# A change to a kernel

A Trainium2 kernel in raw Bass. Each change is traced through the code before it is run; then its result is given, and at the end why.

## The inputs

From the reference program:

~~~python
D_MODEL = 1024
BATCH = 1
SEQ = 1024
DEPTH = 2
DEC_BATCH = 1
DEC_SEQ = 64
PAST_LEN = 256
CHUNK = 64
HEAD_DIM = 64
ROPE_THETA = 10000.0
LN_EPS = 1e-5
D_FF = 4 * D_MODEL
A_WIDTH = D_MODEL // 2
A_GROUPS = 8
A_GROUP_DIM = A_WIDTH // A_GROUPS
A_CHUNK = 128
B_HEADS = (D_MODEL // 2) // HEAD_DIM
B_KV_HEADS = 2
B_GROUP = B_HEADS // B_KV_HEADS
B_WINDOW = 128
B_WIN_CHUNKS = B_WINDOW // CHUNK
C_HEADS = D_MODEL // HEAD_DIM
C_KV_HEADS = 4
C_GROUP = C_HEADS // C_KV_HEADS
IDX_HEADS = 4
IDX_DIM = 64
TOPK_MAX = 256
ATTN_QBLOCK = 128
N_EVEN = (DEPTH + 1) // 2
N_ODD = DEPTH // 2
ALPHA = (2.0 * DEPTH) ** 0.25
BETA = (8.0 * DEPTH) ** -0.25
B_Q = B_HEADS * HEAD_DIM
B_KV = B_KV_HEADS * HEAD_DIM
AB_IN = 2 * A_WIDTH + B_Q + 2 * B_KV
AB_OUT = A_WIDTH + B_Q
AB_SPLITS = (A_WIDTH, 2 * A_WIDTH, 2 * A_WIDTH + B_Q, 2 * A_WIDTH + B_Q + B_KV)
C_Q = C_HEADS * HEAD_DIM
C_KV = C_KV_HEADS * HEAD_DIM
C_QI = IDX_HEADS * IDX_DIM
C_OUT = C_Q
_drawn_inputs = setup_inputs
def setup_inputs(seed: int = 0) -> dict:
    key = jax.random.key(seed)
    ks = jax.random.split(key, 24)
    nrm = lambda k, shape, scale: jax.random.normal(k, shape, jnp.float32) * scale
    b_cache = min(B_WINDOW, PAST_LEN)
    return {
        "x_prompt": nrm(ks[0], (BATCH, SEQ, D_MODEL), 1.0),
        "x_sample": nrm(ks[1], (DEC_BATCH, DEC_SEQ, D_MODEL), 1.0),
        "cache_b_k": nrm(ks[2], (N_EVEN, DEC_BATCH, b_cache, B_KV_HEADS, HEAD_DIM), 1.0),
        "cache_b_v": nrm(ks[3], (N_EVEN, DEC_BATCH, b_cache, B_KV_HEADS, HEAD_DIM), 1.0),
        "cache_c_k": nrm(ks[4], (N_ODD, DEC_BATCH, PAST_LEN, C_KV_HEADS, HEAD_DIM), 1.0),
        "cache_c_v": nrm(ks[5], (N_ODD, DEC_BATCH, PAST_LEN, C_KV_HEADS, HEAD_DIM), 1.0),
        "cache_c_idx": nrm(ks[6], (N_ODD, DEC_BATCH, PAST_LEN, IDX_DIM), 1.0),
        "ab_w_in": nrm(ks[7], (N_EVEN, D_MODEL, AB_IN), D_MODEL ** -0.5),
        "a_ln_g": 1.0 + nrm(ks[8], (N_EVEN, A_WIDTH), 0.01),
        "a_ln_b": nrm(ks[9], (N_EVEN, A_WIDTH), 0.01),
        "a_ws": nrm(ks[10], (N_EVEN, A_GROUPS, A_CHUNK, A_CHUNK), A_CHUNK ** -0.5),
        "a_bs": 1.0 + nrm(ks[11], (N_EVEN, A_GROUPS, A_CHUNK), 0.01),
        "b_sinks": nrm(ks[12], (N_EVEN, B_HEADS), 0.5),
        "ab_w_out": nrm(ks[13], (N_EVEN, AB_OUT, D_MODEL), BETA * AB_OUT ** -0.5),
        "c_w_in": nrm(ks[14], (N_ODD, D_MODEL, C_IN), D_MODEL ** -0.5),
        "c_w_out": nrm(ks[15], (N_ODD, C_OUT, D_MODEL), BETA * C_OUT ** -0.5),
        "ln1_g": 1.0 + nrm(ks[16], (DEPTH, D_MODEL), 0.01),
        "ln1_b": nrm(ks[17], (DEPTH, D_MODEL), 0.01),
        "ln2_g": 1.0 + nrm(ks[18], (DEPTH, D_MODEL), 0.01),
        "ln2_b": nrm(ks[19], (DEPTH, D_MODEL), 0.01),
        "ff_w1": nrm(ks[20], (DEPTH, D_MODEL, D_FF), D_MODEL ** -0.5),
        "ff_w2": nrm(ks[21], (DEPTH, D_FF, D_MODEL), BETA * D_FF ** -0.5),
    }
def setup_inputs(seed=0):
    import zlib
    import numpy as np
    out = dict(_drawn_inputs(seed))
    spreads = {}
    factors = {'a_ln_g': 5.936,
     'a_ln_b': 5.743,
     'a_bs': 8.0,
     'b_sinks': 8.0,
     'ln1_g': 3.422,
     'ln1_b': 3.203,
     'ln2_g': 3.463,
     'ln2_b': 3.395,
     'cache_c_v': 2.927}
    for name, (base, spread) in spreads.items():
        noise = np.random.default_rng([zlib.crc32(name.encode()), seed]).standard_normal(out[name].shape)
        drawn = base * np.exp(spread * noise) if base else spread * noise
        out[name] = __import__('jax').numpy.asarray(drawn.astype(out[name].dtype))
    for name, factor in factors.items():
        out[name] = (out[name] * factor).astype(out[name].dtype)
    return out
~~~

## The kernel

This version passes the check below. Parts that the changes do not touch are left out, as marked.

~~~python
from contextlib import ExitStack
from functools import partial
import numpy as np
import concourse.bass as bass
from concourse import mybir
ALU = mybir.AluOpType
ACT = mybir.ActivationFunctionType
F32 = mybir.dt.float32
F32R = mybir.dt.float32r
I32 = mybir.dt.int32
P = 128
D = 1024
KT = D // P
SEQ = 1024
DEC = 64
# ... lines 16 to 18 left out
SAMPLE = NP_TILES
# ... lines 20 to 35 left out
C_HEADS = 16
C_KV = 4
IDX_HEADS = 4
C_Q = C_HEADS * HD
C_KVW = C_KV * HD
C_QI = IDX_HEADS * HD
C_IN = C_Q + 2 * C_KVW + C_QI + HD + IDX_HEADS
TOPK = 256
TOPK_SAMPLE = min(TOPK, (PAST + DEC) // 4)
COLS = 512
QUARTER = KT // 4
W_SLOTS = 5
FC = 256
N_FC = D_FF // FC
FT = FC // P
MASKED = -1e30
BARRED = -3.0e38
TAKEN = -3.3e38
LARGE = 3.0e38
LEAST_NORMAL = 2.0 ** -126
IDX_COL = C_Q + 2 * C_KVW
IDX_W = C_QI + HD + IDX_HEADS
C_ORDER = [0, 1, SAMPLE, 7, 6, 5, 4, 3, 2]
UNRANKED = 2
C_RANKED = C_ORDER[UNRANKED:]
KEY_SLOTS = NT + 2
OWN = NT + 1
def rows(t):
    return P if t < SAMPLE else DEC
def nkeys(t):
    return (t + 1) * P if t < SAMPLE else PAST + DEC
def key0(t):
# ... lines 68 to 74 stand in the diff
IDX_WIDTH = [max(nkeys(t) for t in C_RANKED[n::RING]) for n in range(RING)]
rows_of_slot = lambda sl: DEC if sl == OWN else P
LAST_TWO = [[t] for t in range(NT - 2)] + [range(NT - 2, NT)]
KEY_QUADS = [range(s0, min(s0 + 4, KEY_SLOTS)) for s0 in range(0, KEY_SLOTS, 4)]
def tok(t):
    return t * P, t * P + rows(t)
RANGES = [(0, 384), (384, 768), (768, TOK)]
class Room:
    def __init__(self, nc, tag, at, end=None):
        self.nc, self.tag, self.at, self.end = nc, tag, at, end or nc.sbuf_usable_end
    def take(self, name, shape, dtype=F32):
        size = 4 * int(np.prod(shape[1:]))
        line = 128 if size >= 512 else 32
        self.at = -(-self.at // line) * line
        x = self.nc.alloc_sbuf_tensor_at(self.tag + name, shape, dtype, offset=self.at)
        self.at += -(-size // 32) * 32
        assert self.at <= self.end, (self.tag, name, self.at - self.end)
        return x
    def from_here(self, tag):
        return Room(self.nc, tag, self.at, self.end)
def encoder(nc, aps):
    with ExitStack() as ctx:
        base = Room(nc, "", -(-nc.sbuf_base // 128) * 128)
        act_at = base.at
        A = base.take("act", [P, NT, D])
        ident = base.take("ident", [P, P])
        ident_r = base.take("ident_r", [P, P], F32R)
        ps = ctx.enter_context(nc.psum_tensor("psum", [P, 8, COLS], F32))
        x2_stored, y_stored = [ctx.enter_context(nc.semaphore(n)) for n in ("x2_stored", "y_stored")]
        x2_dram = nc.dram_tensor("x2_scratch", (TOK, D), F32, kind="Internal").ap()
        aps = dict(aps, x2=x2_dram)
        keep_b = base.from_here("b_")
        va = keep_b.take("va", [P, NT, A_WIDTH])
        kb = keep_b.take("k", [P, NT + 1, P])
        vb = keep_b.take("v", [P, NT + 1, P])
        keep_c = base.from_here("c_")
        kc = keep_c.take("k", [P, NT + 2, C_KVW])
        vc = keep_c.take("v", [P, NT + 2, C_KVW])
        ki = keep_c.take("k_idx", [P, NT + 2, 2 * HD])
        qi = keep_c.take("q_idx", [P, NT, C_QI])
        wi = keep_c.take("w_idx", [P, NT, IDX_HEADS])
        split = Room(nc, "", max(keep_b.at, keep_c.at))
        mhalf = split.take("minus_half", [P, 1])
# ... lines 118 to 127 stand in the diff
        piece = 4 * QUARTER * COLS
        early_c = EarlyPieces(nc, ctx, "c_in_", [base.at + n * 4 * QUARTER * IDX_W for n in range(3)],
                              aps["c_w_in"], IDX_COL, IDX_W)
        early_0 = EarlyPieces(nc, ctx, "out0_", [w1_at + n * piece for n in range(4)], aps["ab_w_out"], 0, COLS)
        early_1 = EarlyPieces(nc, ctx, "out1_", [top_at - 2 * piece, top_at - piece, top_at], aps["c_w_out"], 0, COLS)
        block_ab_in(nc, aps, split.from_here("ab_in_"), keep_b.from_here("ab_in_"), A, xt, va, kb, vb, ident, ident_r, mhalf, ps)
        block_ab_mixer(nc, aps, split.from_here("ab_mix_"), A, va, kb, vb, ident, early_0, ps)
        block_layer(nc, aps, base.from_here("layer0_"), wide.from_here("layer0w_"), 0, aps["x"], aps["ab_w_out"], A,
# ... lines 136 to 142 stand in the diff
class Split:
    def __init__(self, room, columns):
        self.hi = room.take("xt_hi", [P, KT, columns], F32R)
        self.lo = room.take("xt_lo", [P, KT, TOK + DEC], F32R)
    def high(self, ks, t):
        a, b = tok(t)
        return self.hi[:, ks, a:b] if t < SAMPLE else self.lo[:, ks, TOK:TOK + DEC]
    def low(self, ks, t):
        a, b = tok(t)
        return self.lo[:, ks, a:b]
    def sample(self, k):
        return self.lo[:, k, SEQ:TOK + DEC]
class EarlyPieces:
    def __init__(self, nc, ctx, tag, places, w, c0, width):
        self.arrived = ctx.enter_context(nc.semaphore(tag + "early_arrived"))
        self.pieces = [nc.alloc_sbuf_tensor_at(tag + f"w_early{n}", [P, QUARTER, width], F32, offset=at)
                       for n, at in enumerate(places)]
        self.w, self.columns = w.rearrange("(k p) n -> p k n", p=P), slice(c0, c0 + width)
    def load(self, eng, n):
        eng.dma_start(self.pieces[n][:], self.w[:, QUARTER * n:QUARTER * (n + 1), self.columns]).then_inc(self.arrived, 16)
class Stream:
    def __init__(self, nc, c, tag, room, w, chunks, done, early=(), early_arrived=None):
        self.early, self.early_arrived = early, early_arrived
        self.n_early = len(early)
        self.w = w.rearrange("(k p) n -> p k n", p=P)
        self.chunks = chunks
        self.n = 4 * len(chunks)
        self.raw = room.take("w_raw", [P, 2, QUARTER, COLS], F32)
        self.hi = room.take("w_hi", [P, W_SLOTS, QUARTER, COLS], F32R)
        self.lo = room.take("w_lo", [P, W_SLOTS, QUARTER, COLS], F32R)
        self.arrived = [c(nc.semaphore(tag + f"w_arrived{i}")) for i in range(2)]
        self.hi_made = c(nc.semaphore(tag + "w_hi_made"))
# ... lines 175 to 180 left out
    def load(self, eng, n):
        if n < self.n_early:
            return
        j, q = divmod(n, 4)
        c0, w = self.chunks[j]
        if n >= self.n_early + 2:
            eng.wait_ge(self.lo_made, n - 1)
        eng.dma_start(self.raw_piece(n), self.w[:, QUARTER * q:QUARTER * q + QUARTER, c0:c0 + w]).then_inc(
            self.arrived[(n - self.n_early) % 2], 16)
# ... lines 190 to 255 left out
class Norm:
# ... lines 257 to 271 left out
    def load(self, eng):
        eng.dma_start(self.g[:], self.g_row.to_broadcast([P, self.width])).then_inc(self.loaded, 16)
        eng.dma_start(self.b[:], self.b_row.to_broadcast([P, self.width])).then_inc(self.loaded, 16)
# ... lines 275 to 320 left out
def block_ab_in(nc, aps, room, x_room, A, xt, va, kb, vb, ident, ident_r, mhalf, ps):
    tag = "ab_in_"
    banks = [ps[:, i] for i in range(8)]
    with ExitStack() as s:
# ... lines 325 to 352 left out
        def _(sp):
# ... lines 354 to 364 left out
            for n in (2, 3):
                st.load(sp, n)
            for t in range(2, NT):
                load_x(t)
            st.load(sp, 4)
            ln.load(sp)
            sp.dma_start(table[:, 0:NP_TILES], aps["rope"][0:SEQ].rearrange("(t p) c -> p t c", p=P)).then_inc(table_arrived, 16)
            sp.dma_start(table[0:DEC, SAMPLE], aps["rope"][SEQ:TOK]).then_inc(table_arrived, 16)
            for n in range(5, st.n):
                st.load(sp, n)
# ... lines 375 to 498 left out
def block_ab_mixer(nc, aps, room, A, va, kb, vb, ident, early, ps):
# ... lines 500 to 503 left out
    with ExitStack() as s:
        c = s.enter_context
        sb = lambda name, shape: room.take(name, shape)
# ... lines 507 to 514 left out
        S = sb("scores", [P, B_HEADS, 2 * P])
# ... lines 516 to 534 left out
        nkeys = lambda t: P if t == 0 else (2 * P if t < SAMPLE else P + DEC)
# ... lines 536 to 538 left out
        def kT_keys(t, half):
            flat = kT[half * HD:half * HD + HD].rearrange("p s k -> p (s k)")
            s0 = first_slot(t) * P
            return flat[:, s0:s0 + nkeys(t)]
        @block.sync
        def _(sp):
# ... lines 545 to 554 left out
            for n in range(len(early.pieces)):
                early.load(sp, n)
# ... lines 557 to 563 left out
        def _(act):
# ... lines 565 to 574 left out
            def softmax(t):
                r, nk = rows(t), nkeys(t)
# ... lines 577 to 607 left out
        def _(dve):
# ... lines 609 to 629 left out
            def scores(t):
                r, nk = rows(t), nkeys(t)
# ... lines 632 to 665 left out
        def _(pe):
# ... lines 667 to 694 left out
            def scores(t):
                r, nk = rows(t), nkeys(t)
# ... lines 697 to 746 left out
        self.A, self.hi, self.lo, self.ident, self.bank_of = A, hi, lo, ident, bank_of
# ... lines 748 to 767 left out
def block_layer(nc, aps, room, w_room, layer, resid, w_out, A, xw, xt, ident, mhalf, stored, early, ps, next_early=None):
    w1 = aps["ff_w1"][layer].rearrange("(k p) (n f) -> p k n f", p=P, f=FC)
    w2 = aps["ff_w2"][layer].rearrange("(n f p) d -> p n f d", p=P, f=FT)
    NR = len(RANGES)
    G1 = FT * NR
# ... lines 773 to 793 left out
    with ExitStack() as s:
        c = s.enter_context
        sb = lambda name, shape, dt=F32: room.take(name, shape, dt)
# ... lines 797 to 802 left out
        top = Room(nc, tag, w1_at)
        assert w_room.at <= top.at
        w1_hi, w1_lo = [top.take(n, [P, KT, FC], F32R) for n in ("w1_hi", "w1_lo")]
# ... lines 806 to 839 left out
        def _(sp):
# ... lines 841 to 847 left out
            for n in range(W_SLOTS + 2):
                st.load(sp, n)
                if n == 1:
                    ln1.load(sp)
# ... lines 852 to 857 left out
            for n in range(W_SLOTS + 2, st.n):
                st.load(sp, n)
# ... lines 860 to 862 left out
            ln2.load(sp)
# ... lines 864 to 866 left out
            if next_early is not None:
                sp.wait_ge(w1_lo_made, FT * N_FC)
                for n in range(len(next_early.pieces)):
                    next_early.load(sp, n)
# ... lines 871 to 891 left out
        def w1_high(act, i, f, wait):
            if f == 0:
                act.wait_ge(w1_in, 16 * i + 16)
            if wait:
                act.wait_ge(h_done, G1 * i - G1 + NR * (f + 1))
# ... lines 897 to 905 left out
        def w2_high_last(act, f):
            if f == 0:
                act.wait_ge(w2_in, 16 * N_FC)
            act.wait_ge(h_done, G1 * LAST + NR * (f + 1))
            act.copy(w2_place(w1_hi, f), w2_part(f)).then_inc(w2_hi_made, 1)
        def h_high(act, i, buf, f, settled=True):
            for n in range(NR):
                g = NR * f + n
# ... lines 914 to 993 left out
        def h_low(dve, i, buf, f):
            for n in range(NR):
                g = NR * f + n
# ... lines 997 to 1090 left out
        def first_group(pe, i, g):
            f, n = divmod(g, NR)
# ... lines 1093 to 1106 left out
        def second_product(pe, i, buf, prior, last=False):
            pe.wait_ge(w2_lo_made, i + 1)
            pe.wait_ge(h_lo_made, G1 * i + G1)
            for g in range(G2):
# ... lines 1111 to 1119 left out
                parts = [(buf, f, w2_hi[:, f, d], w2_lo[:, f, d]) for f in range(FT)]
                if last:
                    k = slice(j * COLS // P, (j + 1) * COLS // P)
                    parts += [(1 - buf, f, w2_place(w1_hi, f)[:, k], w2_place(w1_lo, f)[:, k]) for f in range(FT)]
                for n, (hb, f, high, low) in enumerate(parts):
# ... lines 1125 to 1127 left out
                    end = n == len(parts) - 1
# ... lines 1129 to 1151 left out
        def _(pe):
# ... lines 1153 to 1172 left out
            for n in range(NR):
# ... lines 1174 to 1178 left out
            for g in range(NR, G1):
# ... lines 1180 to 1203 left out
class Ranking:
    def __init__(self, nc, c, tag, first, idx, top8, wi, rel, where):
        self.first, self.idx, self.top8, self.wi, self.rel, self.where = first, idx, top8, wi, rel, where
# ... lines 1207 to 1213 left out
    def scored(self, m):
        w, nk = IDX_WIDTH[m % RING], nkeys(C_RANKED[m])
        return self.idx[m % RING][0:rows(C_RANKED[m]), w - nk:w]
    def relu(self, act, m, i):
        t, y = C_RANKED[m], self.count(m, i)
        r, nk = rows(t), nkeys(t)
# ... lines 1220 to 1228 left out
    def mix(self, dve, m, i):
        t, y, out = C_RANKED[m], self.count(m, i), self.scored(m)
        r, nk = rows(t), nkeys(t)
        dve.wait_ge(self.relu_done, y + 1)
        src, w = self.rel[0:r, i % 2, 0:nk], self.wi[0:r, t, i:i + 1]
# ... lines 1234 to 1242 left out
    def prompts(self, m):
        return sum(t < SAMPLE for t in C_RANKED[self.first:m + 1])
    def eight(self, m):
        return self.top8[0:rows(C_RANKED[m]), m % RING]
    def find(self, dve, ranks):
        for m in ranks:
            if m in self.last:
                dve.wait_ge(self.chain, self.last[m])
            elif C_RANKED[m] < SAMPLE:
# ... lines 1252 to 1257 left out
    def take(self, dve, ranks):
        self.find(dve, ranks)
        self.mark(dve, ranks)
# ... lines 1261 to 1263 left out
    def product(self, pe, out, q, m, ki_hh, ki_ll):
        t = C_RANKED[m]
        k0, nk = key0(t), nkeys(t)
# ... lines 1267 to 1272 left out
class Bisect:
    def __init__(self, nc, c, tag, room, scored, bits):
        self.scored, self.bits = scored, bits
# ... lines 1276 to 1280 left out
    def signs(self, act, i, k, junk):
        m = BISECTED[i]
        bias = 0.0 if k == 0 else self.bits[:, i:i + 1].bitcast(F32)
        if k >= 1:
            act.wait_ge(self.moved[i], k)
        act.activation(junk[:, 0:nkeys(C_RANKED[m])], self.scored(m), ACT.Sign, bias=bias, scale=-1.0,
                       accum_out=self.sums[:, i:i + 1]).then_inc(self.summed[i], 1)
    def move(self, dve, i, k):
        above = nkeys(C_RANKED[BISECTED[i]]) - 2 * TOPK
        bits, flip, bit = self.bits[:, i:i + 1], self.flip[:, i:i + 1], STEPS - 1 - k
# ... lines 1291 to 1294 left out
        if k == 0:
            ins = dve.tensor_scalar(bits, flip, 1 << (bit - 1), None, ALU.bitwise_xor)
        elif bit > 0:
            ins = dve.scalar_tensor_tensor(out=bits, in0=flip, scalar=1 << (bit - 1), in1=bits,
                                           op0=ALU.bitwise_xor, op1=ALU.bitwise_xor)
        else:
            ins = dve.tensor_tensor(bits, flip, bits, ALU.bitwise_xor)
        ins.then_inc(self.moved[i], 1)
class Cut:
    def __init__(self, nc, c, tag, sb, scored, bits):
        n = len(BISECTED)
        self.scored, self.bits = scored, bits
# ... lines 1307 to 1315 left out
    def settle(self, dve, junk):
        for i, m in enumerate(BISECTED):
            nk = nkeys(C_RANKED[m])
            ins = dve.tensor_scalar(junk[:, i, 0:nk], self.scored(m), self.bits[:, i:i + 1].bitcast(F32), None,
# ... lines 1320 to 1322 left out
        self.link(dve, dve.tensor_scalar(self.step[:], self.bits[:], 31, 1, ALU.arith_shift_right, ALU.bitwise_or))
        self.link(dve, dve.tensor_tensor(self.step[:], self.step[:], self.up[:], ALU.bitwise_and))
        self.link(dve, dve.tensor_tensor(self.bits[:], self.bits[:], self.step[:], ALU.add))
        self.link(dve, dve.tensor_scalar(self.up[:], self.bits[:], 0x7FFFFFFF, None, ALU.bitwise_and))
        self.link(dve, dve.tensor_scalar(self.normal[:], self.up[:].bitcast(F32), LEAST_NORMAL, None, ALU.is_ge))
        self.link(dve, dve.tensor_tensor(self.cut[:], self.bits[:].bitcast(F32), self.normal[:], ALU.mult))
    MASK_STEPS = 7
    def mask(self, dve, i, step, equal, counted):
        m = BISECTED[i]
        nk, scored, cut = nkeys(C_RANKED[m]), self.scored(m), self.cut[:, i:i + 1]
# ... lines 1333 to 1357 left out
def block_c_in(nc, aps, room, scratch, A, xt, kc, vc, ki, qi, wi, idx, top8, bits, ident_r, x2_stored, early, ps):
# ... lines 1359 to 1363 left out
    with ExitStack() as s:
# ... lines 1365 to 1375 left out
        qi_tok = scratch.take("q_idx_split", [P, SCORED_EARLY, IDX_HEADS, 2, HD], F32R)
        qiS = scratch.take("q_idx_stacked", [P, SCORED_EARLY, IDX_HEADS, P], F32R)
        item_out = lambda m, i: ps[0:rows(C_RANKED[m]), item_banks(m, i)[0]:item_banks(m, i)[-1] + 1].rearrange(
            "p b c -> p (b c)")[:, 0:nkeys(C_RANKED[m])]
        ranking = Ranking(nc, c, tag, 0, idx, top8, wi, rel, item_out)
        bisect = Bisect(nc, c, tag, room, ranking.scored, bits)
# ... lines 1382 to 1403 left out
        def _(sp):
            for n in range(W_SLOTS + 2):
                st.load(sp, n)
# ... lines 1407 to 1409 left out
            sp.dma_start(kc[:, CACHE], tiles(aps["cache_c_k"])).then_inc(loaded, 16)
            sp.dma_start(vc[:, CACHE], tiles(aps["cache_c_v"])).then_inc(loaded, 16)
            for h in range(2):
                sp.dma_start(ki[:, CACHE, h * HD:(h + 1) * HD], tiles(aps["cache_c_idx"])).then_inc(loaded, 16)
            for n in range(W_SLOTS + 2, st.n):
                st.load(sp, n)
            sp.wait_ge(read, 2 * NT)
            sp.dma_start(tiles(aps["p_c_k"]), kc[:, 0:NP_TILES]).then_inc(stored, 16)
            sp.dma_start(tiles(aps["p_c_v"]), vc[:, 0:NP_TILES]).then_inc(stored, 16)
            sp.dma_start(tiles(aps["p_c_idx"]), ki[:, 0:NP_TILES, 0:HD]).then_inc(stored, 16)
            sp.dma_start(aps["s_c_k"], kc[0:DEC, OWN]).then_inc(stored, 16)
            sp.dma_start(aps["s_c_v"], vc[0:DEC, OWN]).then_inc(stored, 16)
            sp.dma_start(aps["s_c_idx"], ki[0:DEC, OWN, 0:HD]).then_inc(stored, 16)
# ... lines 1423 to 1426 left out
        def _(pool):
            for sem_range in finished:
                pool.sem_clear(sem_range)
            for m in range(SCORED_EARLY):
                r = rows(C_RANKED[m])
                pool.wait_ge(qi_hi_made, m + 1)
                pool.tensor_tensor(qi_tok[0:r, m, :, 1], heads_of(qi[:, C_RANKED[m]], r), qi_tok[0:r, m, :, 0],
                                   ALU.subtract).then_inc(qi_lo_made, 1)
        @block.scalar
        def _(act):
# ... lines 1437 to 1443 left out
            for part, r in KEY_PARTS:
                act.copy(ih[0:r, part], ki[0:r, part]).then_inc(ih_made, 1)
            for m in range(SCORED_EARLY):
                r = rows(C_RANKED[m])
                act.copy(qi_tok[0:r, m, :, 0], heads_of(qi[:, C_RANKED[m]], r)).then_inc(qi_hi_made, 1)
# ... lines 1449 to 1451 left out
            for m in range(SCORED_EARLY):
                r = rows(C_RANKED[m])
# ... lines 1454 to 1465 left out
            act.wait_ge(ranking.relu_done, SCORED_EARLY * IDX_HEADS)
# ... lines 1467 to 1473 left out
        def _(dve):
# ... lines 1475 to 1482 left out
            for j in range(len(chunks)):
                for t in range(NT):
# ... lines 1485 to 1501 left out
                    if j == 0:
                        n = IDX_HEADS + 1
                        rope(dve, link, bank[:, 0:n * HD].rearrange("p (h d) -> p h d", d=HD), table[0:r, t], turn, n)
                        dve.tensor_tensor(qi[0:r, t].rearrange("p (h d) -> p h d", d=HD), turn[:, 0, 0:IDX_HEADS],
                                          turn[:, 1, 0:IDX_HEADS], ALU.add)
                        twice = lambda i: turn[:, i, IDX_HEADS:IDX_HEADS + 1].to_broadcast([r, 2, HD])
                        dve.tensor_tensor(ki[0:r, slot].rearrange("p (h d) -> p h d", d=HD), twice(0), twice(1), ALU.add)
                        dve.tensor_copy(wi[0:r, t], bank[:, n * HD:IDX_W]).then_inc(read, 1)
                    elif j >= 2:
                        if g == 2 * NT:
                            dve.wait_ge(ranking.mixed, SCORED_EARLY * IDX_HEADS)
# ... lines 1513 to 1515 left out
                    else:
                        rope(dve, link, bank[:, 0:C_KVW].rearrange("p (h d) -> p h d", d=HD), table[0:r, t], turn, C_KV)
                        dve.tensor_tensor(kc[0:r, slot].rearrange("p (h d) -> p h d", d=HD), turn[:, 0, 0:C_KV],
                                          turn[:, 1, 0:C_KV], ALU.add)
                        dve.tensor_copy(vc[0:r, slot], bank[:, C_KVW:2 * C_KVW]).then_inc(read, 1)
                    if j == 1:
                        if t == 0:
                            for n, (part, kr) in enumerate(KEY_PARTS):
                                dve.wait_ge(ih_made, n + 1)
                                dve.tensor_tensor(il[0:kr, part], ki[0:kr, part], ih[0:kr, part], ALU.subtract).then_inc(il_made, 1)
# ... lines 1526 to 1541 left out
        def _(pe):
            turn = lambda bank, at, src: pe.transpose(bank[:, at:at + src.shape[0]].bitcast(F32R), src,
                                                      ident_r[0:src.shape[0], 0:src.shape[0]])
            def turn_queries(m):
                r = rows(C_RANKED[m])
# ... lines 1547 to 1550 left out
            def beside(t):
# ... lines 1552 to 1564 left out
                    turn_queries(0)
                if t == 3:
                    pe.wait_ge(lo_copied, len(KEY_QUADS))
                    turn_queries(1)
                    turn_queries(2)
                if t == 4:
                    pe.wait_ge(q_copied, SCORED_EARLY)
                for m, i in ITEMS_AT.get(t, []):
                    y = ranking.count(m, i)
                    if m >= 1:
                        pe.wait_ge(ranking.relu_done, max(y - 1, IDX_HEADS))
                    ranking.product(pe, [banks[b] for b in item_banks(m, i)], qiS[:, m, i, 0:rows(C_RANKED[m])], m,
                                    ki_hh, ki_ll)
            for j in range(len(chunks)):
                def ready(t):
                    g = j * NT + t
                    if g >= 4:
                        pe.wait_ge(read, g - 3)
                for tiles in LAST_TWO if j < len(chunks) - 1 else [[t] for t in range(NT)]:
                    halfway = partial(beside, tiles[0]) if j == 1 and len(tiles) == 2 else None
                    st.product(pe, [(t, banks[(j * NT + t) % 4]) for t in tiles], j, xt, ready, halfway)
                    if j == 1:
                        beside(tiles[-1])
def block_c_mixer(nc, room, A, kc, vc, ki, qi, wi, idx, top8, bits, ident, ident_r, next_early, ps):
    tag = "c_mix_"
    NS, HP = KEY_SLOTS, C_HEADS
    ORDER, RANKED, FIRST = C_ORDER, C_RANKED, UNRANKED
    NR = len(RANKED)
    slot0 = lambda t: 0 if t < SAMPLE else NP_TILES
    blocks = lambda t: -(-nkeys(t) // P)
    width = lambda t, b: min(P, nkeys(t) - b * P)
    groups = lambda t: -(-blocks(t) // 4)
# ... lines 1597 to 1603 stand in the diff
            mixes_at[begin[m] + x_mix].append((m, i))
# ... lines 1605 to 1612 stand in the diff
    tile_of = lambda use: ORDER[use[1] // HP] if use[0] == "head" else RANKED[use[1]]
    uses = []
    for x in range(HP * NT):
        uses += [("head", x)] + [("item",) + item for item in items_at[x]]
    place, before, owner, at = {}, {}, {}, 0
    for use in uses:
        n = -(-nkeys(tile_of(use)) // COLS)
        at += at % n
        place[use] = [(at + b) % 4 for b in range(n)]
        before[use] = sorted({owner[b] for b in place[use] if b in owner})
        owner.update({b: use for b in place[use]})
        at += n
    def deep(x):
        return all(len(place[("head", z)]) == 1 for z in range(max(x, 0), x + 3)) if x + 2 < HP * NT else False
    QUERY_AT = [10, 11, 12, 13]
    IDX_SLOTS = max(blocks(t) for t in RANKED[SCORED_EARLY:])
    UNITS = [("k", [0]), ("k", [1]), ("idx", [0, 1, 2, 3]), ("idx", list(range(4, IDX_SLOTS)))]
    UNITS += [("k", [sl]) for sl in (NP_TILES, NP_TILES + 1, OWN, 2, 3, 4, 5, 6, 7)]
    unit_at = {x: 1 + n for n, x in enumerate([2, 4, 6, 15, 18, 21, 24, 31, 33, 35, 37, 40])}
    assert len(unit_at) + 1 == len(UNITS)
    CUT_AT = 1
    with ExitStack() as s:
        c = s.enter_context
        sb = lambda name, shape, dt=F32: room.take(name, shape, dt)
        sem = lambda name: c(nc.semaphore(tag + name))
        k_hh = sb("k_hi_hi", [P, C_KV, NS * P], F32R)
        k_ll = sb("k_lo_lo", [P, C_KV, NS * P], F32R)
        ki_hh = sb("k_idx_hi_hi", [P, IDX_SLOTS * P], F32R)
        ki_ll = sb("k_idx_lo_lo", [P, IDX_SLOTS * P], F32R)
        q_tok = sb("q_split", [P, HP, 2, HD], F32R)
        qS = sb("q_stacked", [P, 2, HP, P], F32R)
        counts = Room(nc, tag, room.at - 4 * HP * P).take("cut_counts", [P, 2, SEQ])
        qi_tok = sb("q_idx_split", [P, 2, IDX_HEADS, 2, HD], F32R)
        qiS = sb("q_idx_stacked", [P, IDX_HEADS, P], F32R)
        early = sb("early_mask", [P, 2 * P])
        nm = sb("minus_max", [P, 2, HP])
        rs = sb("row_sum", [P, 2, HP])
        rden = sb("rden", [P, 2, HP])
        rel = sb("relu", [P, 2, max(nkeys(t) for t in RANKED[SCORED_EARLY:])])
        wide_at = room.at
        S = sb("scores", [P, 2, SEQ])
        E = sb("probs", [P, 2, SEQ])
        pT = sb("probs_T", [P, 2, 8, P])
        assert max(nkeys(t) for t in ORDER[0:3]) <= SEQ - COLS - P
        KRING = 3
        spare = lambda n, name: Room(nc, tag, wide_at + 4 * (SEQ * n + SEQ - COLS)).take(name, [P, COLS], F32R)
        kh = [spare(n, f"k_split_hi{n}") for n in range(KRING)]
        kl = [spare(KRING + n, f"k_split_lo{n}") for n in range(KRING)]
        kh_made, kl_made = sem("k_hi_made"), sem("k_lo_made")
        q_hi_made, q_lo_made = sem("q_hi_made"), sem("q_lo_made")
        qi_hi_made, qi_lo_made = sem("q_idx_hi_made"), sem("q_idx_lo_made")
        masks = sem("masks_made")
        turned, copied = sem("transposed"), sem("transposes_copied")
        s_done, s_read, e_done = sem("scores_done"), sem("scores_read"), sem("probs_ready")
        o_done, o_read, rden_made = sem("outputs_done"), sem("outputs_read"), sem("rden_made")
        banks = [ps[:, i] for i in range(8)]
        srows = rows_of_slot
        wide = lambda use, r, n: ps[0:r, place[use][0]:place[use][-1] + 1].rearrange("p b c -> p (b c)")[:, 0:n]
        ranking = Ranking(nc, c, tag, SCORED_EARLY, idx, top8, wi, rel,
                          lambda m, i: wide(("item", m, i), rows(RANKED[m]), nkeys(RANKED[m])))
# ... lines 1673 to 1678 stand in the diff
            part = split[u % KRING][0:r, 0:w]
            if kind == "k":
                return (part.rearrange("p (h two d) -> p h two d", h=C_KV, two=2),
                        heads_of(kc[:, slots[0]], r).unsqueeze(2).to_broadcast([r, C_KV, 2, HD]))
            return part, ki[:, slots[0]:slots[-1] + 1].rearrange("p s c -> p (s c)")
# ... lines 1684 to 1692 stand in the diff
            pool.memset(early[:], 0.0).then_inc(masks, 1)
            pool.wait_ge(masks, 1)
            pool.memset(early[0:CHUNK, 3 * CHUNK:], MASKED).then_inc(masks, 1)
            def q_idx_low(m):
                r = rows(RANKED[m])
                pool.wait_ge(qi_hi_made, m - SCORED_EARLY + 1)
                pool.tensor_tensor(qi_tok[0:r, m % 2, :, 1], heads_of(qi[:, RANKED[m]], r), qi_tok[0:r, m % 2, :, 0],
                                   ALU.subtract).then_inc(qi_lo_made, 1)
            def q_low(p):
                r = rows(ORDER[p])
                pool.wait_ge(q_hi_made, p + 1)
                pool.tensor_tensor(q_tok[0:r, :, 1], heads_of(A[:, ORDER[p]], r), q_tok[0:r, :, 0],
                                   ALU.subtract).then_inc(q_lo_made, 1)
            def k_low(u):
                pool.wait_ge(kh_made, u + 1)
                high, src = unit_parts(u, kh)
                low, _ = unit_parts(u, kl)
                pool.tensor_tensor(low, src, high, ALU.subtract).then_inc(kl_made, 1)
            k_low(0)
            q_low(0)
            k_low(1)
            for x in range(HP * (NT - 1)):
# ... lines 1715 to 1722 stand in the diff
                    k_low(unit_at[x] + 1)
        @block.scalar
        def _(act):
            n = [0]
            def copy(out, bank):
                act.wait_ge(turned, n[0] + 1)
                act.copy(out, bank).then_inc(copied, 1)
                n[0] += 1
            def q_idx_high(m):
                r = rows(RANKED[m])
                if m >= SCORED_EARLY + 2:
                    act.wait_ge(ranking.i_done, IDX_HEADS * (m - 1 - SCORED_EARLY))
                act.copy(qi_tok[0:r, m % 2, :, 0], heads_of(qi[:, RANKED[m]], r)).then_inc(qi_hi_made, 1)
            def q_high(p):
                r = rows(ORDER[p])
                if p >= 1:
                    act.wait_ge(s_done, HP * (p - 1) + 1)
                act.copy(q_tok[0:r, :, 0], heads_of(A[:, ORDER[p]], r)).then_inc(q_hi_made, 1)
            def idx_queries(m):
                r = rows(RANKED[m])
                if m > SCORED_EARLY:
                    act.wait_ge(ranking.i_done, IDX_HEADS * (m - SCORED_EARLY))
                copy(qiS[:, :, 0:r], quads(banks[4 + n[0] % 2], r))
            def k_high(u):
                high, src = unit_parts(u, kh)
                act.copy(high, src).then_inc(kh_made, 1)
            def unit(u):
                kind, slots = UNITS[u]
                r, k0 = srows(slots[0]), slots[0] * P
                for keys, idx_keys in ((k_hh, ki_hh), (k_ll, ki_ll)):
                    bank = banks[4 + n[0] % 2]
                    if kind == "k":
# ... lines 1755 to 1757 left out
            def queries(p, g):
# ... lines 1759 to 1761 left out
                if p >= 2 and g == 0:
                    act.wait_ge(s_done, HP * (p - 1))
                copy(qS[:, p % 2, 4 * g:4 * g + 4, 0:r], quads(banks[4 + n[0] % 2], r))
            def exp(x):
                p, h = divmod(x, HP)
                r, nk = rows(ORDER[p]), nkeys(ORDER[p])
# ... lines 1768 to 1770 left out
            def copy_probs(x):
                t = ORDER[x // HP]
                r = rows(t)
                if x >= 2:
                    act.wait_ge(o_done, x - 1)
                for g in range(groups(t)):
                    nb = min(4, blocks(t) - 4 * g)
                    bank = quads(banks[4 + n[0] % 2], r)
                    last = width(t, 4 * g + nb - 1)
                    if last == P:
                        copy(pT[:, x % 2, 4 * g:4 * g + nb, 0:r], bank[:, 0:nb])
                    else:
                        act.wait_ge(turned, n[0] + 1)
                        act.copy(pT[:, x % 2, 4 * g:4 * g + nb - 1, 0:r], bank[:, 0:nb - 1])
                        copy(pT[0:last, x % 2, 4 * g + nb - 1, 0:r], bank[0:last, nb - 1])
            k_high(0)
            q_high(0)
            k_high(1)
            unit(0)
            for g in range(4):
                queries(0, g)
            def next_exp(x):
                if x + 1 < HP * NT:
                    exp(x + 1)
                    for m, i in items_at[x + 1]:
                        ranking.relu(act, m, i)
            for x in range(-1, HP * NT):
                p, h = divmod(x, HP)
                if deep(x):
                    next_exp(x)
                if x >= 0:
                    copy_probs(x)
# ... lines 1803 to 1816 stand in the diff
                        unit(unit_at[x])
                        if unit_at[x] + 1 < len(UNITS):
                            k_high(unit_at[x] + 1)
                if not deep(x):
                    next_exp(x)
        @block.vector
        def _(dve):
            def scores(x):
                p, h = divmod(x, HP)
                t = ORDER[p]
                r, nk = rows(t), nkeys(t)
                mask = ranking.scored(p - FIRST) if p >= FIRST else early[0:r, 2 * P - nk:2 * P]
                if h == 0 and p - FIRST in BISECTED:
                    dve.wait_ge(cuts.masked, BISECTED.index(p - FIRST) + 1)
                elif h == 0 and p > FIRST:
                    dve.wait_ge(ranking.chain, ranking.last[p - FIRST])
                dve.wait_ge(s_done, x + 1)
                if x >= 2:
                    dve.wait_ge(e_done, x - 1)
                dve.tensor_tensor_reduce(S[0:r, x % 2, 0:nk], wide(("head", x), r, nk), mask, -HD ** -0.5, LARGE,
                                         ALU.add, ALU.min, nm[0:r, p % 2, h:h + 1]).then_inc(s_read, 1)
            def outputs(p, b):
                t, r = ORDER[p], rows(ORDER[p])
                dve.wait_ge(e_done, HP * p + 8 * b + 8)
                if p >= 2:
                    dve.wait_ge(o_read, 2 * (p - 2) + b + 1)
                dve.reciprocal(rden[0:r, p % 2, 8 * b:8 * b + 8], rs[0:r, p % 2, 8 * b:8 * b + 8]).then_inc(rden_made, 1)
                dve.wait_ge(rden_made, 2 * p + b + 1)
                dve.wait_ge(o_done, HP * p + 8 * b + 8)
                dve.tensor_tensor(A[0:r, t, b * COLS:(b + 1) * COLS].rearrange("p (h d) -> p h d", d=HD),
                                  heads_of(banks[6 + b], r), rden[0:r, p % 2, 8 * b:8 * b + 8].unsqueeze(2).to_broadcast([r, 8, HD]),
                                  ALU.mult).then_inc(o_read, 1)
            cuts.settle(dve, counts)
            dve.wait_ge(masks, 2)
            for x in range(HP * NT):
                p, h = divmod(x, HP)
# ... lines 1853 to 1864 left out
                for m, i in mixes_at[x]:
                    if i == 0 and m > SCORED_EARLY:
                        dve.wait_ge(s_read, begin[m])
# ... lines 1868 to 1877 left out
                if h == HP - 1 and SCORED_EARLY <= p - 1 and p < NT - 1:
# ... lines 1879 to 1881 left out
        def _(pe):
# ... lines 1883 to 1913 left out
            def idx_queries(m):
                r = rows(RANKED[m])
                pe.wait_ge(qi_lo_made, m - SCORED_EARLY + 1)
                group([(h * P, flat(qi_tok[0:r, m % 2, h]), r) for h in range(IDX_HEADS)], ident_r)
                idx_group[m] = n[0]
# ... lines 1919 to 1923 left out
            def scores(x):
                p, h = divmod(x, HP)
                t = ORDER[p]
                r, nk, k0 = rows(t), nkeys(t), key0(t)
# ... lines 1928 to 1939 left out
            def transposes(x):
                t = ORDER[x // HP]
# ... lines 1942 to 1944 left out
                    group([(b % 4 * P, E[0:r, x % 2, b * P:b * P + width(t, b)], r)
                           for b in range(4 * g, min(4 * g + 4, blocks(t)))], ident)
            def values(x, at):
                p, h = divmod(x, HP)
                t = ORDER[p]
                r = rows(t)
                kv, b = h // (C_HEADS // C_KV), h // 8
                pe.wait_ge(copied, at)
                if h % 8 == 0 and p >= 1:
                    pe.wait_ge(o_read, 2 * p + b - 1)
                o = h % 8 * HD
                for kb in range(blocks(t)):
                    w = width(t, kb)
                    mm = pe.matmul(banks[6 + b][0:r, o:o + HD], pT[0:w, x % 2, kb, 0:r],
                                   vc[0:w, slot0(t) + kb, kv * HD:(kv + 1) * HD], start=(kb == 0), stop=(kb == blocks(t) - 1))
                mm.then_inc(o_done, 1)
            unit(0)
            unit_groups[0] = n[0]
            for g in range(4):
                queries(0, g)
            query_groups[0] = n[0]
            ready = {}
            issued = 0
            for x in range(-1, HP * NT):
                p, h = divmod(x, HP)
                while issued < HP * NT and issued <= x + (2 if deep(x) else 1):
                    scores(issued)
                    for m, i in items_at[issued]:
                        item(m, i)
                    issued += 1
                if x >= 0:
                    transposes(x)
# ... lines 1977 to 1984 stand in the diff
                    if x in unit_at:
                        unit(unit_at[x])
                        unit_groups[unit_at[x]] = n[0]
                    if x >= 1:
                        values(x - 1, ready[x - 1])
            values(HP * NT - 1, ready[HP * NT - 1])
def rope_table():
    inv = np.exp(-np.float32(np.log(THETA)) * np.arange(HALF, dtype=np.float32) / np.float32(HALF)).astype(np.float32)
    pos = np.concatenate([np.arange(SEQ), PAST + np.arange(DEC)]).astype(np.float32)
    ang = (pos[:, None] * inv[None, :]).astype(np.float32)
    cos, sin = np.cos(ang), np.sin(ang)
    return np.concatenate([cos, cos, -sin, sin], axis=1).astype(np.float32)
OUTPUTS = [
    ("y_prompt", (SEQ, D), (1, SEQ, D)),
    ("y_sample", (DEC, D), (1, DEC, D)),
    ("p_b_k", (B_WIN, B_KV * HD), (1, 1, B_WIN, B_KV, HD)),
    ("p_b_v", (B_WIN, B_KV * HD), (1, 1, B_WIN, B_KV, HD)),
    ("p_c_k", (SEQ, C_KVW), (1, 1, SEQ, C_KV, HD)),
    ("p_c_v", (SEQ, C_KVW), (1, 1, SEQ, C_KV, HD)),
    ("p_c_idx", (SEQ, HD), (1, 1, SEQ, HD)),
    ("s_a_v", (DEC, A_WIDTH), (1, 1, DEC, A_WIDTH)),
    ("s_b_k", (DEC, B_KV * HD), (1, 1, DEC, B_KV, HD)),
    ("s_b_v", (DEC, B_KV * HD), (1, 1, DEC, B_KV, HD)),
    ("s_c_k", (DEC, C_KVW), (1, 1, DEC, C_KV, HD)),
    ("s_c_v", (DEC, C_KVW), (1, 1, DEC, C_KV, HD)),
    ("s_c_idx", (DEC, HD), (1, 1, DEC, HD)),
]
def kernel(x_prompt, x_sample, cache_b_k, cache_b_v, cache_c_k, cache_c_v, cache_c_idx,
           ab_w_in, a_ln_g, a_ln_b, a_ws, a_bs, b_sinks, ab_w_out, c_w_in, c_w_out,
           ln1_g, ln1_b, ln2_g, ln2_b, ff_w1, ff_w2):
    import concourse.bacc as bacc
# ... lines 2016 to 2039 left out
    ins = {k: np.ascontiguousarray(v) for k, v in ins.items()}
    nc = bacc.Bacc("TRN2", target_bir_lowering=False, num_devices=1)
    aps, arrays = {}, {}
    for k, v in ins.items():
# ... lines 2044 to 2050 left out
~~~

## The check

Each version is built for the chip and then run in the instruction-level simulator with its race detector on. The run must end, and the outputs must be finite and agree with the reference within bounds. A version can fail by a data race, a semaphore race, a deadlock, NaN or inf, wrong values, a read of memory that it has not written, or a refusal by the build. The simulator fills memory that was never written with NaN and refuses most reads of bytes that still belong to an earlier tile.

## Change 1, to the kernel above

~~~diff
--- before.py
+++ after.py
@@ -68,7 +68,7 @@
     return 0 if t < SAMPLE else NP_TILES * P
 def rounds(m):
     return (TOPK if C_RANKED[m] < SAMPLE else TOPK_SAMPLE) // 8
-RING = 4
+RING = 5
 SCORED_EARLY = 3
 BISECTED = [1, 2]
 STEPS = 32
@@ -118,10 +118,10 @@
         halves_at = split.at
         wide = split.from_here("layer_")
         xt, xw = Split(split, SEQ), Split(wide, TOK)
-        top_at = (nc.sbuf_usable_end - 4 * (sum(IDX_WIDTH) + 8 * RING + 2 * 8)) // 128 * 128
+        top_at = (nc.sbuf_usable_end - 4 * (sum(IDX_WIDTH[0:RING - 1]) + 8 * RING + 2 * 8)) // 128 * 128
         top = Room(nc, "c_", top_at)
-        rank0_at = top_at + 4 * (IDX_WIDTH[RING - 1] + IDX_WIDTH[0] - nkeys(C_RANKED[0]))
-        idx = {n: top.take(f"idx_scores{n}", [P, IDX_WIDTH[n]]) for n in [RING - 1, *range(RING - 1)]}
+        rank0_at = top_at + 4 * (IDX_WIDTH[RING - 2] + IDX_WIDTH[0] - nkeys(C_RANKED[0]))
+        idx = {n: top.take(f"idx_scores{n}", [P, IDX_WIDTH[n]]) for n in [RING - 2, *range(RING - 2)]}
         top8 = top.take("top8", [P, RING, 8])
         bits = top.take("threshold_bits", [P, len(BISECTED)], I32)
         w1_at = (split.end - 2 * 4 * KT * FC) // 128 * 128
@@ -136,7 +136,7 @@
                     xw, xt, ident, mhalf, x2_stored, early_0, ps, early_c)
         block_c_in(nc, aps, Room(nc, "c_in_", split.at, rank0_at), Room(nc, "c_in_scratch_", act_at, act_at + 4 * NT * D),
                    A, xt, kc, vc, ki, qi, wi, idx, top8, bits, ident_r, x2_stored, early_c, ps)
-        block_c_mixer(nc, Room(nc, "c_mix_", halves_at, top_at - 2 * piece), A, kc, vc, ki, qi, wi, idx, top8, bits,
+        block_c_mixer(nc, Room(nc, "c_mix_", halves_at, top_at - piece), A, kc, vc, ki, qi, wi, idx, top8, bits,
                       ident, ident_r, early_1, ps)
         block_layer(nc, aps, base.from_here("layer1_"), wide.from_here("layer1w_"), 1, aps["x2"], aps["c_w_out"], A,
                     xw, xt, ident, mhalf, y_stored, early_1, ps)
@@ -1597,7 +1597,7 @@
     items_at = [[] for _ in range(HP * NT)]
     mixes_at = [[] for _ in range(HP * NT)]
     rounds_at = [[] for _ in range(HP * NT)]
-    begin = {m: 12 if m == SCORED_EARLY else HP * (m - 1) for m in range(SCORED_EARLY, NR)}
+    begin = {m: 12 if m == SCORED_EARLY else HP * (m - 2) for m in range(SCORED_EARLY, NR)}
     for m in range(SCORED_EARLY, NR):
         for i, (x_item, x_mix) in enumerate([(-2, 0), (-1, 1), (2, 3), (3, 4)]):
             items_at[begin[m] + x_item].append((m, i))
@@ -1605,8 +1605,8 @@
     def spread(m, count, lo, hi):
         for j in range(count):
             rounds_at[lo + j * (hi - lo) // count].append(m)
-    for m, parts in {3: [(13, 18, 48), (11, 48, 64), (8, 64, 80)], 4: [(5, 53, 64), (12, 64, 80), (15, 80, 96)],
-                     5: [(4, 69, 80), (11, 80, 96), (17, 96, 112)], 6: [(2, 85, 96), (10, 96, 112), (20, 112, 128)]}.items():
+    for m, parts in {3: [(17, 18, 48), (9, 48, 64), (6, 64, 80)], 4: [(3, 38, 48), (11, 48, 64), (9, 64, 80), (9, 80, 96)],
+                     5: [(6, 64, 80), (10, 80, 96), (16, 96, 112)], 6: [(2, 80, 96), (5, 96, 112), (25, 112, 128)]}.items():
         assert sum(count for count, _, _ in parts) == rounds(m)
         for count, lo, hi in parts:
             spread(m, count, lo, hi)
@@ -1673,6 +1673,7 @@
         heads_of = lambda x, r: x[0:r].rearrange("p (h d) -> p h d", d=HD)
         quads = lambda bank, r: bank.rearrange("p (b q) -> p b q", q=P)[:, :, 0:r]
         cuts = Cut(nc, c, tag, sb, ranking.scored, bits)
+        idx[RING - 1] = sb(f"idx_scores{RING - 1}", [P, IDX_WIDTH[RING - 1]])
         def unit_parts(u, split):
             kind, slots = UNITS[u]
             r, w = srows(slots[0]), COLS if kind == "k" else len(slots) * P
@@ -1684,9 +1685,9 @@
         block = c(nc.Block())
         @block.sync
         def _(sp):
-            next_early.load(sp, 0)
             next_early.load(sp, 1)
             sp.wait_ge(s_read, HP * (4 + FIRST + 1))
+            next_early.load(sp, 0)
             next_early.load(sp, 2)
         @block.gpsimd
         def _(pool):
@@ -1715,8 +1716,8 @@
                 p, h = divmod(x, HP)
                 if x == 1:
                     q_idx_low(SCORED_EARLY)
-                if h == 2 and SCORED_EARLY < p + 2 < NR:
-                    q_idx_low(p + 2)
+                if h == 2 and SCORED_EARLY < p + 3 < NR:
+                    q_idx_low(p + 3)
                 if h == 5:
                     q_low(p + 1)
                 if x in unit_at and unit_at[x] + 1 < len(UNITS):
@@ -1803,14 +1804,14 @@
                     if x == 1:
                         q_idx_high(SCORED_EARLY)
                     if p + 1 < NT:
-                        if h == 2 and SCORED_EARLY < p + 2 < NR:
-                            q_idx_high(p + 2)
+                        if h == 2 and SCORED_EARLY < p + 3 < NR:
+                            q_idx_high(p + 3)
                         if h == 5:
                             q_high(p + 1)
                         if x == 7:
                             idx_queries(SCORED_EARLY)
-                        if h == 7 and SCORED_EARLY < p + 2 < NR:
-                            idx_queries(p + 2)
+                        if h == 7 and SCORED_EARLY < p + 3 < NR:
+                            idx_queries(p + 3)
                         if h in QUERY_AT:
                             queries(p + 1, QUERY_AT.index(h))
                     if x in unit_at:
@@ -1977,8 +1978,8 @@
                     ready[x] = n[0]
                     if x == 7:
                         idx_queries(SCORED_EARLY)
-                    if h == 7 and SCORED_EARLY < p + 2 < NR:
-                        idx_queries(p + 2)
+                    if h == 7 and SCORED_EARLY < p + 3 < NR:
+                        idx_queries(p + 3)
                     if h in QUERY_AT and p + 1 < NT:
                         queries(p + 1, QUERY_AT.index(h))
                         query_groups[p + 1] = n[0]
~~~

### Trace

1. The hunks in order.
   - `RING` goes from 4 to 5, touching `IDX_WIDTH`, `top8` slots and `idx[m % RING]`.
   - `top_at` now counts `IDX_WIDTH[0:4]`. `rank0_at` and the `idx` placement order use `RING - 2`, so the order is slots 3, 0, 1, 2 from `top_at`.
   - The `c_mix_` room ends at `top_at - piece` rather than `top_at - 2 * piece`.
   - `begin[m]` becomes `HP * (m - 2)` for m of 4 or more, and the round table is rewritten.
   - `idx[4]` is taken inside `block_c_mixer`.
   - On the sync queue, early piece 0 moves behind the `s_read` wait, beside piece 2.
   - GpSimd, scalar and PE prepare index queries at `p + 3` rather than `p + 2`.

2. Widths. `C_RANKED` is [8, 7, 6, 5, 4, 3, 2] for m = 0..6, with key counts 320, 1024, 896, 768, 640, 512, 384.
   - With RING 4: slot 0 holds m 0 and 4 (640), slot 1 holds m 1 and 5 (1024), slot 2 holds m 2 and 6 (896), slot 3 holds m 3 (768).
   - With RING 5: slot 0 holds m 0 and 5 (512), slot 1 holds m 1 and 6 (1024), slot 2 holds m 2 (896), slot 3 holds m 3 (768), slot 4 holds m 4 (640).

3. Does the top area fit? It is allotted 4*(3200 + 40 + 16) = 13024 bytes. The takes are 3072 + 2048 + 4096 + 3584 = 12800 (all multiples of 128), then `top8` 160 and `bits` 32, which makes 12992. It fits. The old allotment was 13504, so `top_at` rises by 384 or 512 according to the end's alignment (512 if the end is a multiple of 128). `rank0_at` was `top_at` + 4352 and becomes `top_at` + 3840, so it is unchanged with a 512 rise.

4. Does the `c_in_` room still stop below live scores? m = 0 uses columns 192..511 of slot 0, starting at `top_at` + 3072 + 768 = `top_at` + 3840, which is exactly `rank0_at`. Closed.

5. Does `idx[4]` fit, and is it defined in time? The old mixer contents ended at or below old `top_at` - 8192, which is new `top_at` - 8704 with the 512 rise. `idx[4]` adds 2560 bytes plus at most 96 of alignment and ends at or below `top_at` - 6048. The new limit is `top_at` - 4096. With a 384 rise it still fits. `Ranking` stores the same `idx` dictionary object, so the new key is visible to it. `block_c_in` scores only m = 0, 1, 2, so slot 4 is not needed earlier.

6. Does piece 0, at [`top_at` - 8192, `top_at` - 4096), hit anything live? Everything older ends below `top_at` - 8192, so only `idx[4]` can overlap. That is m = 4, read at p = 6, x = 96..111. `sp.wait_ge(s_read, HP * (4 + FIRST + 1))` is 16 * 7 = 112, which needs x = 111 to have completed. Piece 0 is properly held back. Piece 1, at [`top_at` - 4096, `top_at`), lies above the room's end and is free.

7. Does piece 2 hit anything live? `early_1` places it at `top_at`, and a piece is 4 * 2 * 512 = 4096 bytes, so it writes [`top_at`, `top_at` + 4096). Slot 3 covers [`top_at`, `top_at` + 3072) and slot 0 covers [`top_at` + 3072, `top_at` + 5120). So the piece overwrites slot 3 and the first 1024 bytes of slot 0, columns 0..255.

8. Who uses these bytes last? Slot 3 is m = 3, read at p = 5, x = 80..95, and 112 covers it. Slot 0 now has m = 5 as its last tenant. `scored(5)` takes `self.idx[5 % 5 = 0]` with w = 512 and nk = 512, so columns 0..511, all of it. It is read as `mask = ranking.scored(p - FIRST)` at p = 7, by `dve.tensor_tensor_reduce(S..., wide(...), mask, ...)` for x = 112..127.
   - In the old layout slot 0's last tenant was m = 4, at p = 6, x = 96..111, so the bound 112 was exact. m = 5 then lived in slot 1, beginning at `top_at` + 3072 + 2560 = 5632, beyond the piece.
   - The ring change moved m = 5 into slot 0, while the bound still speaks of m = 4.

9. Could another wait order the piece 2 DMA after x = 127? The sync block has only three loads and the one wait. `next_early.load` issues `dma_start` with an increment and no wait of its own. At `s_read` = 112 the vector engine has finished x = 111 and has sixteen reads of columns 0..255 to come. For x = 112 it waits on `ranking.chain`, on `s_done` ≥ 113 and on `e_done` ≥ 111, none of which comes from the DMA. No edge runs either way. The Trainium skill's DMA page says that semaphore waits happen on the issuing sequencer before dispatch and the DMA engines wait on none, so nothing later holds the write back. The order is open on every schedule: a DMA write over bytes still being read, with weights read as the mask if it lands early.

10. Slot reuse elsewhere. m = 5 is mixed first at x = 48, behind `dve.wait_ge(s_read, begin[m])` = 48, and m = 0 was read at p = 2, x = 32..47. m = 6 waits 64, and m = 1 was read at x = 48..63. m = 4 waits 32 with a fresh slot. These close.

11. Query timing. `p + 3` makes m = 4 at p = 1, with `idx_queries` at x = 23. Its first item is at 30, issued in the loop trip x = 28 at the earliest. For m = 5 the queries are at x = 39 and the first item at 46; for m = 6 at 55 and 62. `q_idx_high(5)` waits `i_done` ≥ 4, meaning m = 3's items, issued at x ≤ 15. `idx_queries(4)` waits `i_done` ≥ 4, also already issued. The three engines' conditions change alike. No cycle appears.

12. Rounds. m = 3: 17 + 9 + 6 = 32; m = 4: 3 + 11 + 9 + 9 = 32; m = 5: 6 + 10 + 16 = 32; m = 6: 2 + 5 + 25 = 32. The assert holds. First rounds at 38, 64 and 80 follow the last mixes at 36, 52 and 68. Last rounds fall before 80, 96, 112 and 128, the x at which each tile's heads begin. Bank lists come from the recomputed `place` and `before`.

13. Load order 1, 0, 2 on one semaphore: the consumer's wait is in left-out lines, so nothing is concluded.

14. Weighing. Space, slot reuse, query order and rounds hold. The decisive finding is piece 2 against `idx[0]` as m = 5's mask: 1024 bytes per partition are written after x = 111 while x = 112..127 read them, with no ordering. It is present on every schedule, and wrong values would only be its consequence. The forecast is that the race detector reports the piece 2 write against the mask reads in the vector engine's `scores`.

Verdict before the run: it fails with a data race (chance of passing: 4 in 100).

### Result

The version failed with a data race.

~~~text
RaceCondition: Single-core race (core 0)
WRITE(out1_w_early2_80) without proper synchronization with prior op WRITE(c_idx_scores0_66) which is DVE instruction #1867, but this WRITE is only synchronized with DVE instructions through #1866. The current op is SDMA packets on HWDGE queue of SP (qSPDynamicHW) engines 0,1,2,3,4,5,6,7,8,9,10,11,12,13,14,15 (#140 on engine 0).
Prior Instruction I-10931 : DVE MatchReplace wait:S[c_mix_ranking_steps]>=207 out=[dt.float32@c_idx_scores0_66_set:[[512, 128], [1, 512]]] in=[dt.float32@c_top8_69_set:[[40, 128], [1, 8]], dt.float32@c_idx_scores0_66_set:[[512, 128], [1, 512]]] imm_value=-3.3e+38  update:S[c_mix_ranking_steps]++1
Current Instruction I-8839 :  SP DMACopy out=[dt.float32@out1_w_early2_80_set:[[1024, 128], [512, 2], [1, 512]]] in=[dt.float32@in_c_w_out_set+524288:[[1024, 128], [131072, 2], [1, 512]]] queue=qSPDynamicHW mode=Copy oob_is_err=True cce_op=AluOpType.bypass single_packet=False ant_dge_precooked=True  update:S[out1_early_arrived]+=16
~~~

## Trying a fix

Steps 7 to 9 found it: `out1_w_early2` lies over `c_idx_scores0`, now m = 5's. The message pairs the load with a MatchReplace there, DVE #1867, synchronized only through #1866. Piece 2 alone needs a later wait: m = 5 is read through x = 127, so 128.

~~~diff
--- before.py
+++ after.py
@@ -1689,4 +1689,5 @@
             sp.wait_ge(s_read, HP * (4 + FIRST + 1))
             next_early.load(sp, 0)
+            sp.wait_ge(s_read, HP * (5 + FIRST + 1))
             next_early.load(sp, 2)
         @block.gpsimd
~~~

At `s_read` = 128 all of m = 5's rounds and mask reads are past, while m = 6 lies in slot 1 beyond the piece. Scores run to x = 143, so 128 is reached, and nothing in the mixer is seen to wait on the load. Space and semaphore totals stay. The remaining risk is the early pieces' order 1, 0, 2, whose consumer's wait is left out, or another race hidden by this one. Chance of passing: 88 in 100.

The patched version passed the check.

The run confirms that waiting for `s_read` = 128 before piece 2 is enough; the patched version was not run on a chip. It is a cure: the last mask read of m = 5 is at x = 127, and its rounds come before it on the same engine. The patch keeps the ring of five and gives up the overlap of piece 2's load with the heads x = 112 to 127.

## Why change 1 failed

The rule rests on the Trainium skill's DMA page: semaphore waits happen on the issuing sequencer before dispatch and the DMA engines wait on none, so a load over a slot must be ordered after its last tenant's last use. Before the change that tenant was m = 4, and the slot of m = 5 began at byte 5632 from `top_at`, past the piece. On a chip the unordered load could corrupt scores or weights (not run).

The trace in hindsight. The forecast was right, and by the real cause. Steps 7 and 8 decided it, with step 9's finding that no edge runs either way: piece 2 over slot 0, m = 5 its last tenant, the bound 112 covering only m = 4.

Step 14 is false in its pair: "the piece 2 write against the mask reads"; the message names MatchReplace's write to `c_idx_scores0`. Step 9's "has finished x = 111 and has sixteen reads of columns 0..255 to come" holds in its first half only for the scores at x = 111, and undercounts in its second: that MatchReplace also reads and writes the slot after #1866, before the sixteen mask reads.

The sums in steps 3, 5, 10, 11 and 12 recount correctly. That a round follows the scores at x = 111 rests on left-out lines; the message agrees with it. Step 13 left the order 1, 0, 2 open; the patched version keeps that order and passed.

To carry over. When a ring's length changes, recompute which tenant uses each slot last, and check every later write laid over that slot against that tenant's last write and last read, since a fixed wait bound may still describe the old tenant.
